# A change to a kernel

A Trainium2 kernel in Tile. Each change is traced through the code before it is run; then its result is given, and at the end why.

## The reference

~~~python
import numpy as np
def setup_inputs():
    batch, m, k, n = 16, 512, 512, 512
    return {
        "a": np.random.randn(batch, k, m).astype(np.float32),
        "b": np.random.randn(batch, n, k).astype(np.float32),
    }
def reference(a: np.ndarray, b: np.ndarray) -> np.ndarray:
    return np.matmul(a.transpose(0, 2, 1), b.transpose(0, 2, 1)).astype(np.float32)
import numpy as _np_drawn
_drawn = setup_inputs
def setup_inputs():
    _np_drawn.random.seed(27415084)
    return _drawn()
~~~

## The kernel

This version passes the check below.

~~~python
from contextlib import ExitStack
import concourse.bass as bass
import concourse.tile as tile
from concourse import bass_utils, mybir
from concourse.masks import make_identity
from concourse._compat import with_exitstack
@with_exitstack
def kernel_body(
    ctx: ExitStack,
    tc: tile.TileContext,
    a: bass.AP,
    b: bass.AP,
    out: bass.AP,
):
    nc = tc.nc
    P = 128
    B, K, M = a.shape
    _, N, _ = b.shape
    KO = K // P
    MO = M // P
    NO = N // P
    f32 = mybir.dt.float32
    cdt = mybir.dt.bfloat16
    a_v = a.rearrange("b (ki ko) m -> b ki ko m", ko=KO)
    b_v = b.rearrange("b (ni no) k -> b ni no k", no=NO)
    out_v = out.rearrange("b (mi mo) n -> b mi mo n", mo=MO)
    const = ctx.enter_context(tc.tile_pool(name="const", bufs=1))
    identity = const.tile([P, P], f32)
    make_identity(nc, identity)
    a_pool = ctx.enter_context(tc.tile_pool(name="a_pool", bufs=5))
    b_pool = ctx.enter_context(tc.tile_pool(name="b_pool", bufs=5))
    ac_pool = ctx.enter_context(tc.tile_pool(name="ac_pool", bufs=3))
    bt_pool = ctx.enter_context(tc.tile_pool(name="bt_pool", bufs=3))
    o_pool = ctx.enter_context(tc.tile_pool(name="o_pool", bufs=6))
    psum_t = ctx.enter_context(tc.tile_pool(name="psum_t", bufs=4, space=bass.MemoryType.PSUM))
    psum_o = ctx.enter_context(tc.tile_pool(name="psum_o", bufs=4, space=bass.MemoryType.PSUM))
    LAG = 3
    o_tiles = {}
    for i in range(B):
        b_sb = b_pool.tile([P, NO, K], f32)
        nc.sync.dma_start(b_sb, b_v[i])
        a_sb = a_pool.tile([P, KO, M], f32)
        nc.sync.dma_start(a_sb, a_v[i])
        a_bf = ac_pool.tile([P, KO, M], cdt)
        for rk in range(KO):
            nc.scalar.copy(a_bf[:, rk, :], a_sb[:, rk, :])
        a_br = a_bf.rearrange("p rk (pm rm) -> p rk rm pm", rm=MO)
        b_sr = b_sb.rearrange("p no (pk rk) -> p no rk pk", rk=KO)
        bt_sb = bt_pool.tile([P, KO, N], cdt)
        bt_w = bt_sb.rearrange("p rk (ni no) -> p rk no ni", no=NO)
        for rk in range(KO):
            bt_ps = psum_t.tile([P, NO, P], f32)
            for no in range(NO):
                nc.tensor.transpose(bt_ps[:, no, :], b_sr[:, no, rk, :], identity)
            nc.vector.tensor_copy(bt_w[:, rk, :, :], bt_ps)
        o_sb = o_pool.tile([P, MO, N], f32)
        o_tiles[i] = o_sb
        for rm in range(MO):
            o_ps = psum_o.tile([P, N], f32)
            for rk in range(KO):
                nc.tensor.matmul(
                    o_ps,
                    a_br[:, rk, rm, :],
                    bt_sb[:, rk, :],
                    start=(rk == 0),
                    stop=(rk == KO - 1),
                )
            if rm % 2 == 0:
                nc.scalar.copy(o_sb[:, rm, :], o_ps)
            else:
                nc.vector.tensor_copy(o_sb[:, rm, :], o_ps)
        if i >= LAG:
            nc.sync.dma_start(out_v[i - LAG], o_tiles.pop(i - LAG))
    for j in range(B - LAG, B):
        nc.sync.dma_start(out_v[j], o_tiles.pop(j))
_INS = ['a', 'b']
_OUTS = [((16, 512, 512), 'float32')]
def kernel(**inputs):
    import numpy as _np
    import concourse.bacc as _bacc
    import concourse.tile as _tile
    from concourse import mybir as _mybir
    from concourse.bass_utils import run_bass_kernel_spmd as _run
    nc = _bacc.Bacc("TRN2", target_bir_lowering=False, num_devices=1)
    arrays, args = {}, []
    for name in _INS:
        a = _np.ascontiguousarray(inputs[name])
        if a.dtype.kind in "iu":
            a = a.astype(_np.int64)
        arrays[f"in_{name}_dram"] = a
        args.append(nc.dram_tensor(f"in_{name}_dram", a.shape, _mybir.dt.from_np(a.dtype), kind="ExternalInput").ap())
    for i, (shape, dtype) in enumerate(_OUTS):
        dt = _mybir.dt.from_np(_np.dtype(dtype))
        args.append(nc.dram_tensor(f"out_{i}_dram", shape, dt, kind="ExternalOutput").ap())
    with _tile.TileContext(nc) as tc:
        kernel_body(tc, *args)
    r = _run(nc, [arrays], core_ids=[0])
    got = tuple(r.results[0][f"out_{i}_dram"] for i in range(len(_OUTS)))
    return got[0]
~~~

## The check

Each version is built for the chip and then run in the instruction-level simulator with its race detector on. The run must end, and the outputs must be finite and agree with the reference within bounds. A version can fail by a data race, a semaphore race, a deadlock, NaN or inf, wrong values, a read of memory that it has not written, or a refusal by the build. The simulator fills memory that was never written with NaN and refuses most reads of bytes that still belong to an earlier tile. Tile gives a tile its slot at its first write; tiles of one tag take their slots in the order in which the code first writes them, while other ready work may be reordered; a deadlock over slots is found when the kernel is built. The race detector takes semaphore waits and drains, with what follows from them, as order. Queue order serves between TensorE's matmuls and transposes, except in the row-tile case below; on another engine it does not order a compute instruction's write after an earlier compute instruction's read, whatever the distance. It also counts as data races, when nothing orders them, two engines on one PSUM bank and 32-partition quadrant, reads included; two matmuls from different row tiles of one tiling mode into one bank and quadrant; and two Pool instructions in which different Q7 cores both read or both write the same 16 partitions, the cores being counted from each operand's start partition. A wait on an engine's compute instruction covers its earlier compute instructions. Most reads of SBUF or PSUM bytes last written under another tensor's name are refused, padding included.

## Change 1, to the kernel above

~~~diff
--- before.py
+++ after.py
@@ -17,62 +17,166 @@
     B, K, M = a.shape
     _, N, _ = b.shape
     KO = K // P
+    KJ = KO // 2
     MO = M // P
     NO = N // P
+    assert B % 2 == 0
     f32 = mybir.dt.float32
     cdt = mybir.dt.bfloat16
     a_v = a.rearrange("b (ki ko) m -> b ki ko m", ko=KO)
     b_v = b.rearrange("b (ni no) k -> b ni no k", no=NO)
     out_v = out.rearrange("b (mi mo) n -> b mi mo n", mo=MO)
-    const = ctx.enter_context(tc.tile_pool(name="const", bufs=1))
-    identity = const.tile([P, P], f32)
-    make_identity(nc, identity)
-    a_pool = ctx.enter_context(tc.tile_pool(name="a_pool", bufs=5))
-    b_pool = ctx.enter_context(tc.tile_pool(name="b_pool", bufs=5))
-    ac_pool = ctx.enter_context(tc.tile_pool(name="ac_pool", bufs=3))
-    bt_pool = ctx.enter_context(tc.tile_pool(name="bt_pool", bufs=3))
-    o_pool = ctx.enter_context(tc.tile_pool(name="o_pool", bufs=6))
-    psum_t = ctx.enter_context(tc.tile_pool(name="psum_t", bufs=4, space=bass.MemoryType.PSUM))
-    psum_o = ctx.enter_context(tc.tile_pool(name="psum_o", bufs=4, space=bass.MemoryType.PSUM))
-    LAG = 3
-    o_tiles = {}
-    for i in range(B):
-        b_sb = b_pool.tile([P, NO, K], f32)
-        nc.sync.dma_start(b_sb, b_v[i])
-        a_sb = a_pool.tile([P, KO, M], f32)
-        nc.sync.dma_start(a_sb, a_v[i])
-        a_bf = ac_pool.tile([P, KO, M], cdt)
-        for rk in range(KO):
-            nc.scalar.copy(a_bf[:, rk, :], a_sb[:, rk, :])
-        a_br = a_bf.rearrange("p rk (pm rm) -> p rk rm pm", rm=MO)
-        b_sr = b_sb.rearrange("p no (pk rk) -> p no rk pk", rk=KO)
-        bt_sb = bt_pool.tile([P, KO, N], cdt)
-        bt_w = bt_sb.rearrange("p rk (ni no) -> p rk no ni", no=NO)
-        for rk in range(KO):
-            bt_ps = psum_t.tile([P, NO, P], f32)
-            for no in range(NO):
-                nc.tensor.transpose(bt_ps[:, no, :], b_sr[:, no, rk, :], identity)
-            nc.vector.tensor_copy(bt_w[:, rk, :, :], bt_ps)
-        o_sb = o_pool.tile([P, MO, N], f32)
-        o_tiles[i] = o_sb
-        for rm in range(MO):
-            o_ps = psum_o.tile([P, N], f32)
-            for rk in range(KO):
-                nc.tensor.matmul(
-                    o_ps,
-                    a_br[:, rk, rm, :],
-                    bt_sb[:, rk, :],
-                    start=(rk == 0),
-                    stop=(rk == KO - 1),
-                )
-            if rm % 2 == 0:
-                nc.scalar.copy(o_sb[:, rm, :], o_ps)
-            else:
-                nc.vector.tensor_copy(o_sb[:, rm, :], o_ps)
-        if i >= LAG:
-            nc.sync.dma_start(out_v[i - LAG], o_tiles.pop(i - LAG))
-    for j in range(B - LAG, B):
-        nc.sync.dma_start(out_v[j], o_tiles.pop(j))
+    LOADS = 4
+    OUTS = 7
+    LAG = 5
+    with tc.tile_critical():
+        sb = lambda name, shape, dt: ctx.enter_context(nc.sbuf_tensor(name, shape, dt))
+        ps = lambda name, shape, dt: ctx.enter_context(nc.psum_tensor(name, shape, dt))
+        sem = lambda name: ctx.enter_context(nc.semaphore(name))
+        a_sb = [sb(f"a_sb{s}", [P, KO, M], f32) for s in range(LOADS)]
+        b_sb = [sb(f"b_sb{s}", [P, NO, K], f32) for s in range(LOADS)]
+        o_sb = [sb(f"o_sb{s}", [P, MO, N], f32) for s in range(OUTS)]
+        a_bf = [sb(f"a_bf{s}", [P, KO, M], cdt) for s in range(2)]
+        b_bf = [sb(f"b_bf{s}", [P, NO, K], cdt) for s in range(2)]
+        bt_sb = [sb(f"bt_sb{s}", [P, KJ, N], f32) for s in range(2)]
+        identity = sb("identity", [P, P], f32)
+        bt_ps = [ps(f"bt_ps{s}", [P, KJ, NO, P], f32) for s in range(2)]
+        o_ps = [ps(f"o_ps{s}", [P, N], f32) for s in range(MO)]
+        a_in = [sem(f"a_in{s}") for s in range(LOADS)]
+        b_in = [sem(f"b_in{s}") for s in range(LOADS)]
+        o_out = [sem(f"o_out{s}") for s in range(OUTS)]
+        turned = sem("turned")
+        summed = sem("summed")
+        id_go = sem("id_go")
+        bc_go = sem("bc_go")
+        bt_go = sem("bt_go")
+        ac_go = sem("ac_go")
+        oa_go = sem("oa_go")
+        od_go = sem("od_go")
+        def transposes(pe, x, y):
+            w = b_bf[x][:].bitcast(f32).rearrange("p no (pk j) -> p no j pk", j=KJ)
+            for j in range(KJ):
+                for no in range(NO):
+                    last = pe.transpose(bt_ps[y][:, j, no, :], w[:, no, j, :], identity[:])
+            last.then_inc(turned, 1)
+        def take(pe, s):
+            pe.wait_ge(s, 1).then_inc(s, -1)
+        def matmuls(pe, x, y, waits):
+            a_r = a_bf[x][:].rearrange("p rk (pm rm) -> p rk rm pm", rm=MO)
+            bt_h = bt_sb[y][:].bitcast(cdt).rearrange("p j (n h) -> p j h n", h=2)
+            for rm in range(MO):
+                waits(rm)
+                for rk in range(KO):
+                    last = pe.matmul(
+                        o_ps[rm][:],
+                        a_r[:, rk, rm, :],
+                        bt_h[:, rk // 2, rk % 2, :],
+                        start=(rk == 0),
+                        stop=(rk == KO - 1),
+                    )
+                last.then_inc(summed, 1)
+        with nc.Block() as block:
+            @block.sync
+            def _(sp):
+                for i in range(B + LAG):
+                    s, use = i % LOADS, i // LOADS
+                    if i < B:
+                        if use:
+                            sp.wait_ge(turned, i - LOADS + 1)
+                        sp.dma_start(b_sb[s][:], b_v[i]).then_inc(b_in[s], 16)
+                        if use:
+                            sp.wait_ge(summed, MO * (i - LOADS) + 1)
+                        sp.dma_start(a_sb[s][:], a_v[i]).then_inc(a_in[s], 16)
+                    j = i - LAG
+                    if j >= 0:
+                        if j + 1 < B:
+                            sp.wait_ge(summed, MO * (j + 2))
+                        else:
+                            sp.wait_ge(oa_go, 4)
+                            sp.wait_ge(od_go, 4)
+                        sp.dma_start(out_v[j], o_sb[j % OUTS][:]).then_inc(o_out[j % OUTS], 16)
+                for s in range(OUTS):
+                    sp.wait_ge(o_out[s], 16 * len(range(s, B, OUTS)))
+            @block.gpsimd
+            def _(pool):
+                pool.memset(identity[:], 0.0).then_inc(id_go, 1)
+                pool.wait_ge(id_go, 1)
+                pool.affine_select(
+                    out=identity[:],
+                    in_=identity[:],
+                    compare_op=mybir.AluOpType.not_equal,
+                    fill=1.0,
+                    base=0,
+                    pattern=[[-1, P]],
+                    channel_multiplier=1,
+                ).then_inc(id_go, 1)
+            @block.vector
+            def _(dve):
+                def cast(i):
+                    dve.wait_ge(b_in[i % LOADS], 16 * (i // LOADS + 1))
+                    dve.tensor_copy(b_bf[i % 2][:], b_sb[i % LOADS][:]).then_inc(bc_go, 1)
+                def turn(i):
+                    dve.wait_ge(turned, i + 1)
+                    dve.tensor_copy(
+                        bt_sb[i % 2][:].rearrange("p j (ni no) -> p j ni no", no=NO),
+                        bt_ps[i % 2][:].rearrange("p j no ni -> p j ni no"),
+                    ).then_inc(bt_go, 1)
+                cast(0)
+                cast(1)
+                turn(0)
+                for i in range(B):
+                    if i + 1 < B:
+                        turn(i + 1)
+                    if i >= OUTS:
+                        dve.wait_ge(o_out[i % OUTS], 16 * (i // OUTS))
+                    for rm in (0, 2):
+                        dve.wait_ge(summed, MO * i + rm + 1)
+                        dve.tensor_copy(o_sb[i % OUTS][:, rm, :], o_ps[rm][:]).then_inc(od_go, 1)
+                        if rm == 0 and i + 2 < B:
+                            cast(i + 2)
+            @block.scalar
+            def _(act):
+                def cast(i):
+                    act.wait_ge(a_in[i % LOADS], 16 * (i // LOADS + 1))
+                    act.copy(a_bf[i % 2][:], a_sb[i % LOADS][:]).then_inc(ac_go, 1)
+                cast(0)
+                for i in range(B):
+                    if i + 1 < B:
+                        cast(i + 1)
+                    if i >= OUTS:
+                        act.wait_ge(o_out[i % OUTS], 16 * (i // OUTS))
+                    for rm in (1, 3):
+                        act.wait_ge(summed, MO * i + rm + 1)
+                        act.copy(o_sb[i % OUTS][:, rm, :], o_ps[rm][:]).then_inc(oa_go, 1)
+            @block.tensor
+            def _(pe):
+                def steady(rm):
+                    take(pe, (od_go, oa_go)[rm % 2])
+                def first(rm):
+                    pass
+                def last(rm):
+                    pe.wait_ge((od_go, oa_go)[rm % 2], 1 + rm // 2)
+                def multiply(x, y, waits):
+                    take(pe, bt_go)
+                    take(pe, ac_go)
+                    matmuls(pe, x, y, waits)
+                def turn(x):
+                    take(pe, bc_go)
+                    transposes(pe, x, x)
+                pe.wait_ge(id_go, 2)
+                turn(0)
+                turn(1)
+                multiply(0, 0, first)
+                turn(0)
+                multiply(1, 1, steady)
+                with pe.Fori(0, (B - 4) // 2) as _i:
+                    turn(1)
+                    multiply(0, 0, steady)
+                    turn(0)
+                    multiply(1, 1, steady)
+                multiply(0, 0, steady)
+                turn(1)
+                multiply(1, 1, last)
 _INS = ['a', 'b']
 _OUTS = [((16, 512, 512), 'float32')]
 def kernel(**inputs):
~~~

### Trace

1. The diff, in order.
 - `KJ = KO // 2` = 2; `assert B % 2 == 0` holds for 16.
 - The pools go. One `tc.tile_critical()` holds named SBUF tensors: 4 `a_sb`, 4 `b_sb`, 7 `o_sb`, 2 each of `a_bf`, `b_bf`, `bt_sb`, and `identity`.
 - PSUM: 2 `bt_ps` of [128, 2, 4, 128] f32 and 4 `o_ps` of [128, 512] f32.
 - Semaphores: per-slot DMA ones, plus `turned`, `summed`, `id_go`, `bc_go`, `bt_go`, `ac_go`, `oa_go`, `od_go`.
 - Transposes now act on bf16 pairs viewed as f32; a `pe.Fori` loops on the tensor queue only.

2. Space. SBUF per partition: `a_sb` 4×8 KiB = 32, `b_sb` 32, `o_sb` 56, `a_bf` 2×4 = 8, `b_bf` 8, `bt_sb` 2×(2×512×4 = 4 KiB) = 8, identity 0.5. The sum is 144.5 KiB against about 208. PSUM: each `bt_ps` is 4 KiB = 2 banks, so 4 banks; `o_ps` takes 4; total 8 of 8. Each transpose output is 512 bytes at offset (j·4+no)·512, inside one bank. Both spaces fit.

3. Values through the packed transpose. `b_bf` [128, 4, 512] bf16 viewed as f32 is [128, 4, 256]; "(pk j)" with j=2 gives pk 0..127. Word 2·pk+j holds k = 4pk+2j and 4pk+2j+1. After transposition partition pk holds words j for row n. `bt_h[:, rk//2, rk%2, :]` gives k = 4pk+rk. `a_v` puts k = ki·4+ko in partition ki, so `a_bf[:, rk]` holds k = 4p+rk. They match. n = ni·4+no: `bt_sb` viewed "(ni no)" receives `bt_ps` "p j ni no". Match. Output row m = pm·4+rm; `out_v` uses "(mi mo)". Match.

4. Does an f32 transpose preserve arbitrary bit pairs? The Trainium skill's PSUM page says transposes write the input dtype uncast, so transpose mode moves data. `pe.transpose(out, in, identity)` is the passing code's own call with f32 in, f32 out and f32 identity; there the values were ordinary floats. Here each word's high half is a bf16 normal value, so the word is a normal f32 with a sensible exponent unless the high bf16 is zero or subnormal, which for randn is practically absent. A word that is a finite f32 multiplied by 1.0 with zeros added also returns its bits if fp32 is exact. NaN patterns need a high half with exponent 255, absent here. The vector copy f32→f32 through fp32 is exact too. The bits pass.

5. Is the moving operand legal: `bt_h` has step 2 over 512 bf16 elements; `a_r` step 4 over 128, used before. A [128,512] bf16 moving operand of unit or other step fits the 4-D pattern. The transpose input `w[:, no, j, :]` steps 2 f32 words. The vector turn reads PSUM [p, j, ni, no] and writes [p, j, ni, no]: 3 free dims each, across two banks, f32. Legal; the skill's advanced page allows one instruction to read multiple PSUM banks.

6. Cumulative semaphore `turned`: incremented only by PE. Turn order: batches 0, 1, then after multiply 0 turn(0) is batch 2, multiply 1, loop: turn(1)=3, mult 2, turn(0)=4, mult 3; six trips reach turn 14, mult 13. Tail: multiply(0)=14, turn(1)=15, multiply(1)=15. Totals 16 turns, 16 multiplies.

7. Counting semaphores drained by `take`: wait ≥1 then −1. `bc_go`: DVE increments, PE decrements. Could a wait be met by different increments? All increments come from one engine in order, and the value is consumed in order; a pending count of 2 (casts 0 and 1) still orders the first. Does the wait ≥1 then imply the nth cast is done? After n−1 decrements, value ≥1 means ≥n increments, so yes. But do the decrement and the increment race? Increment and decrement on distinct engines commute, and only PE waits on it. Yet `oa_go` and `od_go` are also waited on by sync at the end: `wait_ge(oa_go, 4)`.

8. Follow that. `od_go` gets 2 per batch: 32. PE's takes: multiply 0 none; multiplies 1..14 steady, two each = 28; multiply 15 waits without decrementing: rm 0 `wait_ge(od_go, 1)`, rm 2 `wait_ge(od_go, 2)`. Remaining 32−28 = 4. SP, for j=15, waits ≥4 on both. Can 4 be reached earlier with a transient value? SP arrives after j=14's `wait_ge(summed, 64)`, so every take has executed by then, since all matmuls are done. Value then is increments minus 28; ≥4 means 32. The order is fixed through `summed`. In the last multiply, value at rm 0 ≥1 means 29 evictions, batch 14 rm 0; at rm 2 ≥2 means 30. Correct.

9. Order of the decrement against the last waits: takes are PE's own queue, and the increment sits on the wait instruction. A decrement of a sequencer instruction: is it applied before the next take's wait reads it? If a decrement lagged, a next wait could see the stale 1. Both are on the PE sequencer, the wait's own update; takes of one semaphore are also separated by matmuls. `take(bt_go)` once per multiply. The detector must see it ordered; same queue, same semaphore. Closes reasonably.

10. WAR on `b_bf`: cast(i+2) writes slot i%2 after DVE waited `summed` ≥ 4i+1 with PE's turn i earlier; turn(i) also waited `turned`. Closed. `a_bf`: Scalar cast(i+1) writes slot (i+1)%2, last read by multiply i−1. Prior Scalar wait: rm 3 of batch i−1, `summed` ≥ 4(i−1)+4, all of that multiply. Closed. `bt_sb`: DVE turn(i+1) writes the slot of multiply i−1; DVE's prior wait was only rm 2: `summed` ≥ 4(i−1)+3. The rm 3 matmuls may still be reading. But turn(i+1) waits `turned` ≥ i+2; PE transposes for batch i+1 come after multiply i−1 in PE order (turn 2 follows multiply 0), and a wait on an engine's compute instruction covers its earlier compute instructions. Closed. For i=0, first use.

11. `bt_ps[x]`: PE turn of batch n rewrites after DVE turn(n−2) read it; PE took `bt_go` for n−2 in multiply n−2 beforehand. Closed. `o_ps[rm]`: takes `od_go`/`oa_go` for batch i−1's rm: k-th take = k-th increment. Banks are distinct per rm. Closed. Transposes 2 KiB banks: each `start` touches only its own.

12. `o_sb` slot reuse: engines wait `o_out[i%7]` ≥16·(i//7). DMA out j waits `summed` ≥ 4(j+2): multiply j+1 complete; its rm takes required evictions of batch j all done (rm 0..3). Closed transitively. `b_sb`: SP waits `turned` ≥ i−3, transposes of batch i−4, behind `bc_go`. `a_sb`: `summed` ≥ 4(i−4)+1, behind `ac_go`. Closed.

13. Deadlock: SP at i=6, j=1 waits `summed` 12, batch 2, loaded. At i=7, j=2 waits batch 3. At i=15, j=10 waits batch 11. Loads always run ahead. DVE cast(i+2) sits between rm 0 and rm 2 of batch i; PE turn(i+2) comes after multiply i, which of the evictions needs those of batch i−1 only. DVE turn(i+1) before evictions of i: PE turn i+1 precedes multiply i. Scalar cast(i+1) needs load only; out slot waits at i=7 need DMA 0. No cycle. DMA semaphores: next increment of `o_out[s]` at j+7 follows evictions that waited the previous; `a_in`, `b_in` likewise follow casts.

14. Identity: memset then `affine_select` with wait between; PE waits 2. Same tensor names throughout; bitcast views keep the name. Every byte is written before read.

15. Forecast: no fault stands. The riskiest access is `bt_sb` rewritten by DVE while rm 3 could read, closed by `dve.wait_ge(turned, i + 1)`; the residual risk is the decrementing semaphores under the race detector, where each has one incrementer and ordered waits. A pass is expected.

Verdict before the run: it passes the check (chance of passing: 77 in 100).

### Result

The version passed the check.

## Why change 1 passed

A near version failed with a data race:

~~~text
RaceCondition: Single-core race (core 0)
WRITE(a_bf2) without proper synchronization with prior op READ(a_bf2) which is PE instruction #125, but this WRITE is only synchronized with PE instructions through #124.
Prior Instruction I-511 :  PE Matmult out=[dt.float32@o_ps3_set:[[512, 128], [1, 512]]] in=[dt.bfloat16@bt_sb0_set:[[2048, 128], [2, 512]], dt.bfloat16@a_bf2_set+3:[[2048, 128], [4, 128]]] start_tensor_calc=True stop_tensor_calc=False tile_size=(128, 128) tile_position=(0, 0) 
Current Instruction I-337 : ACT TensorCopy wait:S[a_in2]>=32 out=[dt.bfloat16@a_bf2_set:[[2048, 128], [1, 2048]]] in=[dt.float32@a_sb2_set:[[2048, 128], [1, 2048]]]  update:S[ac_go]++1
~~~

From that version to this one (the hunks that bear on the fault; 2 others are left out):

~~~diff
--- before.py
+++ after.py
@@ -37,5 +37,5 @@
         b_sb = [sb(f"b_sb{s}", [P, NO, K], f32) for s in range(LOADS)]
         o_sb = [sb(f"o_sb{s}", [P, MO, N], f32) for s in range(OUTS)]
-        a_bf = [sb(f"a_bf{s}", [P, KO, M], cdt) for s in range(4)]
+        a_bf = [sb(f"a_bf{s}", [P, KO, M], cdt) for s in range(2)]
         b_bf = [sb(f"b_bf{s}", [P, NO, K], cdt) for s in range(2)]
         bt_sb = [sb(f"bt_sb{s}", [P, KJ, N], f32) for s in range(2)]
@@ -139,5 +139,5 @@
                 def cast(i):
                     act.wait_ge(a_in[i % LOADS], 16 * (i // LOADS + 1))
-                    act.copy(a_bf[i % 4][:], a_sb[i % LOADS][:]).then_inc(ac_go, 1)
+                    act.copy(a_bf[i % 2][:], a_sb[i % LOADS][:]).then_inc(ac_go, 1)
                 cast(0)
                 for i in range(B):
@@ -146,5 +146,5 @@
                     if i >= OUTS:
                         act.wait_ge(o_out[i % OUTS], 16 * (i // OUTS))
-                    for rm in (0, 2):
+                    for rm in (1, 3):
                         act.wait_ge(summed, MO * i + rm + 1)
                         act.copy(o_sb[i % OUTS][:, rm, :], o_ps[rm][:]).then_inc(oa_go, 1)
@@ -172,10 +172,10 @@
                 with pe.Fori(0, (B - 4) // 2) as _i:
                     turn(1)
-                    multiply(2, 0, steady)
+                    multiply(0, 0, steady)
                     turn(0)
-                    multiply(3, 1, steady)
-                multiply(2, 0, steady)
+                    multiply(1, 1, steady)
+                multiply(0, 0, steady)
                 turn(1)
-                multiply(3, 1, last)
+                multiply(1, 1, last)
 _INS = ['a', 'b']
 _OUTS = [((16, 512, 512), 'float32')]
~~~

The easiest place to break was the reuse of `a_bf`. `act.copy(a_bf[i % 2][:], ...)`, called as `cast(i + 1)`, overwrites the buffer that the multiply of batch i−1 read. The `a_in` wait orders the load but does not cover that multiply. The line that orders the overwrite is ACT's own eviction loop `for rm in (1, 3)`: its last wait in trip i−1 is `summed` ≥ 4(i−1)+4, after all sixteen matmuls of that batch. PE's `multiply(0, 0, ...)` and `multiply(1, 1, ...)` read the slots that `i % 2` wrote.

The near version had ACT on `for rm in (0, 2)`, so the last wait was 4(i−1)+3 and left the rm 3 group uncovered. The message agrees: the prior read writes `o_ps3` and reads `a_bf2_set+3` (rm 3), one instruction past the PE instructions covered. The write waits for `a_in2` ≥ 32, which is `cast(6)`.

Four slots did not help. PE's loop repeated `multiply(2, 0)` and `multiply(3, 1)`, so batch 4 likely read `a_bf2` although ACT had put batch 4 in `a_bf0`. `cast(6)` followed only `summed` ≥ 19, while batch 4 completes at 20. With the race gone, those slots would still have given wrong values (not run).

The deciding rule, a compute engine's overwrite of a buffer that another engine reads needs a wait covering every earlier read, comes from the message.

The trace in hindsight. Step 10 decided it: "Prior Scalar wait: rm 3 of batch i−1, `summed` ≥ 4(i−1)+4, all of that multiply", exactly the wait that the near version lacks. Step 15 instead named `bt_sb` as riskiest; that access is closed by `turned`, as step 10 says. One clause of step 13 is false: "PE turn i+1 precedes multiply i" fails at i = 14, since the tail runs `multiply(0, 0, steady)` (batch 14) before its `turn(1)` (batch 15), as step 6 lists. It does no harm, because multiply 14 takes DVE's turn and ACT's cast of batch 14 and both engines' evictions of batch 13; DVE makes its part before it waits for turn 15, and ACT never waits for `turned`. Step 9's "Closes reasonably" was a guess about decrementing semaphores under the detector, and step 4 rested partly on "if fp32 is exact" for packed pairs. The pass settles both in the simulator only; it settles nothing about the chip.

To carry over. When a hand-synchronised kernel reuses a buffer, check that some wait which the writing engine has passed before the overwrite covers the final matmul that read that slot, and that the reader's fixed slot numbers follow the writer's modulus.
